# A change to a kernel

A Trainium2 kernel in raw Bass. Each change is traced through the code before it is run; then its result is given, and at the end why.

## The inputs

From the reference program:

~~~python
D_MODEL = 2048
BATCH = 1
SEQ = 256
DEPTH = 1
N_META = 16
NORM_EPS = 1e-6
L2_EPS = 1e-6
GDN_HEADS = 8
GDN_DK = 128
GDN_DV = 128
GDN_CONV = 4
GDN_CHUNK = 64
MLA_HEADS = 8
MLA_Q_LORA = 768
MLA_KV_LORA = 512
MLA_D_NOPE = 128
MLA_D_ROPE = 64
MLA_DV = 128
ROPE_THETA = 10000.0
ATTN_BLOCK = 128
RWKV_HEADS = 16
RWKV_N = 64
RWKV_W = RWKV_HEADS * RWKV_N
RWKV_DECAY_LORA = 64
RWKV_A_LORA = 64
RWKV_G_LORA = 160
RWKV_LN_EPS = 64e-5
RWKV_IN = 3 * RWKV_W + RWKV_DECAY_LORA + RWKV_A_LORA + RWKV_G_LORA
N_BRANCH = 3
BRANCH_W = 1024
N_GROUPS = 4
EXPERTS_PER_GROUP = 8
N_EXPERTS = N_GROUPS * EXPERTS_PER_GROUP
TOP_K = 2
D_EXPERT = 512
MOE_BLOCK = 128
GDN_QK = GDN_HEADS * GDN_DK
GDN_VW = GDN_HEADS * GDN_DV
IN_SPLITS = (GDN_QK, GDN_QK, GDN_VW, GDN_VW, GDN_HEADS, GDN_HEADS,
             MLA_Q_LORA, MLA_KV_LORA, MLA_D_ROPE, RWKV_IN, N_BRANCH * D_MODEL)
D_IN = sum(IN_SPLITS)
kernel_name = 'hybrid_gdn_mla_rwkv7_hmoe'
F32 = jnp.float32
~~~

The reference program's inputs, by name, type and shape:

~~~text
x: float32 [1, 256, 2048]
meta_tokens: float32 [16, 2048]
norm_mix: float32 [1, 2048]
w_in: float32 [1, 2048, 14960]
gdn_conv: float32 [1, 4, 3072]
gdn_a_log: float32 [1, 8]
gdn_dt_bias: float32 [1, 8]
gdn_norm: float32 [1, 128]
mla_q_norm: float32 [1, 768]
mla_w_q_up: float32 [1, 768, 1536]
mla_kv_norm: float32 [1, 512]
mla_w_kv_up: float32 [1, 512, 2048]
rwkv_mu: float32 [1, 3360]
rwkv_w0: float32 [1, 1024]
rwkv_w2: float32 [1, 64, 1024]
rwkv_a0: float32 [1, 1024]
rwkv_a2: float32 [1, 64, 1024]
rwkv_g2: float32 [1, 160, 1024]
rwkv_k_k: float32 [1, 1024]
rwkv_k_a: float32 [1, 1024]
rwkv_r_k: float32 [1, 16, 64]
rwkv_ln_w: float32 [1, 1024]
rwkv_ln_b: float32 [1, 1024]
w_branch: float32 [1, 3, 1024, 2048]
w_out: float32 [1, 2048, 2048]
norm_ffn: float32 [1, 2048]
w_router_group: float32 [1, 2048, 4]
b_router_group: float32 [1, 4]
w_router_expert: float32 [1, 2048, 32]
b_router_expert: float32 [1, 32]
w_exp_gate: float32 [1, 32, 2048, 512]
w_exp_up: float32 [1, 32, 2048, 512]
w_exp_down: float32 [1, 32, 512, 2048]
norm_final: float32 [2048]
~~~

## The kernel

This version passes the check below. Parts that the changes do not touch are left out, as marked.

~~~python
from contextlib import ExitStack
import numpy as np
import concourse.bass as bass
from concourse import mybir
ALU = mybir.AluOpType
ACT = mybir.ActivationFunctionType
AX = mybir.AxisListType
F32 = mybir.dt.float32
I32 = mybir.dt.int32
U32 = mybir.dt.uint32
ds = bass.ds
D, SEQ, META = 2048, 256, 16
# ... lines 13 to 17 left out
KT = D // 128
# ... lines 19 to 26 left out
NE, NG, EPG, DE = 32, 4, 8, 512
CAP = 64
# ... lines 29 to 49 left out
def constants():
# ... lines 51 to 66 left out
    lt = (p % 32)[:, None] < q[None]
# ... lines 68 to 86 left out
    put("iota8", np.tile(np.arange(8)[None], (128, 1)))
    put("iota32", np.tile(np.arange(32)[None], (128, 1)))
# ... lines 89 to 116 left out
N_MERGE = 86
N_OUT = N_MERGE + 72
M_SMALL, M_QKV, M_QUP, M_KVUP, M_Z, M_RKV, M_LORA = 0, 15, 39, 55, 75, 83, 107
M_MERGE = 131
M_OUT = M_MERGE + 96
def uses_with(n):
    if n < N_QUP:
        return n + 1
    if n < N_KVUP:
        return M_QUP + 2 * (n - N_QUP) + 2
    if n < N_Z:
        return M_KVUP + 5 * (n - N_KVUP) + 5
    if n < N_LORA:
        return M_Z + n - N_Z + 1
    if n < N_MERGE:
        return M_LORA + (16 if n == N_LORA else 24)
    if n < N_OUT:
        pair, what = divmod(n - N_MERGE, 3)
        return M_MERGE + 4 * pair + (4, 1, 3)[what]
    return M_OUT + 2 * ((n - N_OUT) // 2) + 2
BRANCHES = (1, 0, 2)
def program(nc, x, meta, par, con, w_in, w_q_up, w_kv_up, w2, a2, g2, w_branch, w_out,
# ... lines 139 to 146 left out
    with ExitStack() as ctx:
        def sem(name):
            return ctx.enter_context(nc.semaphore(name))
        arena = ctx.enter_context(nc.sbuf_tensor("arena", [128, 53200], F32))
        psum = [ctx.enter_context(nc.psum_tensor(f"bank{i}", [128, 512], F32)) for i in range(8)]
        place = [0]
        def view(at, *shape):
            n = int(np.prod(shape))
            a = arena[:, at:at + n]
            if len(shape) == 2:
                a = a.rearrange("p (a b) -> p a b", a=shape[0])
            if len(shape) == 3:
                a = a.rearrange("p (a b c) -> p a b c", a=shape[0], b=shape[1])
            if len(shape) == 4:
                a = a.rearrange("p (a b c d) -> p a b c d", a=shape[0], b=shape[1], c=shape[2])
            return a
# ... lines 163 to 169 left out
        def con_(name, rows=128):
            return CONST[0:rows, CON.at[name]:CON.at[name] + CON.width[name]]
        def par_(name, j=0, rows=128):
            return PARAM[0:rows, PAR.at[name] + j:PAR.at[name] + j + 1]
        ident = con_("ident")
        stats = new(400)
        A_RING = place[0]
        ring = new(4, 2048)
# ... lines 178 to 182 left out
        W0 = place[0]
# ... lines 184 to 231 left out
        wld = [sem(f"weights_loaded{i}") for i in range(4)]
        pdone = sem("products_done")
# ... lines 234 to 281 left out
        def pe_gdn(pe):
# ... lines 283 to 323 left out
            def tokens(c):
                if c:
                    pe.wait_ge(k_tc, c)
                for a in range(2):
                    for h in range(8):
                        at = 256 * a + 128 * (h // 4)
                        mm = pe.matmul(psum[4][32 * (h % 4):32 * (h % 4) + 32, at:at + 128], QK[:, 1 + a, h, C * c:C * c + C],
                                       ident, start=True, stop=True, tile_position=(0, 32 * (h % 4)))
# ... lines 332 to 382 left out
        def act_gdn(act):
# ... lines 384 to 411 left out
            for i in range(17):
# ... lines 413 to 416 left out
                if i:
# ... lines 418 to 420 left out
                    act.activation(RN[:, (i - 1) % 2, :], psum[4 + (i - 1) % 2][:, 0:TP], ACT.Sqrt, bias=con_("eps")).then_inc(l_rt, 1)
# ... lines 422 to 426 left out
            def keep(c):
# ... lines 428 to 431 left out
                for q in range(GQ):
                    act.activation(KD[:, c % 2, q, :], psum[4][:, 128 * q:128 * q + 128], ACT.Copy,
                                   scale=grow(3)[:, 2 * c + q:2 * c + q + 1])
                    act.activation(VB[:, c % 2, q, :], psum[4][:, 256 + 128 * q:384 + 128 * q], ACT.Copy,
                                   scale=grow(0)[:, 2 * c + q:2 * c + q + 1])
                act.drain().then_inc(k_tc, 1)
            keep(0)
            for c in range(NC):
# ... lines 440 to 444 left out
                act.activation(VN.rearrange("p a b -> p (a b)"), psum[6][:, 0:256], ACT.Copy).then_inc(k_vc, 1)
                if c:
                    if c > 1:
                        act.wait_ge(k_oo, c - 1)
                    for q in range(GQ):
                        act.activation(O1[:, q, :], psum[5][:, 256 + 128 * q:384 + 128 * q], ACT.Copy,
                                       scale=grow(5)[:, 2 * c + q:2 * c + q + 1])
# ... lines 452 to 458 left out
            act.activation(stats[:, 40:56], stats[:, 24:40], ACT.Sqrt, scale=1.0 / 128, bias=con_("eps")).then_inc(k_nr, 1)
# ... lines 460 to 477 left out
        def v_gdn(v):
# ... lines 479 to 497 left out
            v.tensor_tensor(GU2, g4.broadcast_to([128, n, C]), con_("m_gt").unsqueeze(1).broadcast_to([128, n, C]), ALU.mult).then_inc(b_g, 1)
# ... lines 499 to 600 left out
        H2 = view(A_RING + 8192, 2, D)
# ... lines 602 to 611 left out
        r_yn, r_yt, r_v1, r_v2, r_y = sem("y_normed"), sem("y_turned"), sem("y_variance"), sem("y_root"), sem("rwkv_output")
        mg_in, mg_done = sem("merge_inputs"), sem("merged")
        xh, h2s = sem("residual_loaded"), sem("residual_added")
# ... lines 615 to 621 left out
        def sp_rest(sp, load):
            load(N_LORA, w2, ring[0:64, N_LORA % 4, 0:BR])
            sp.dma_start(ring[64:128, N_LORA % 4, 0:BR], a2).then_inc(wld[N_LORA % 4], 16)
# ... lines 625 to 627 left out
            def merge_loads(turn, s):
                b = BRANCHES[turn]
                wb = w_branch[b].rearrange("(k p) n -> p k n", p=128)
                for pair in range(4):
# ... lines 632 to 634 left out
                    for j in range(2):
                        load_w(n + 1 + j, win[:, :, IN0_GATE + D * b + at + 128 * j:IN0_GATE + D * b + at + 128 * (j + 1)], 16, 128)
            def load_w(n, src, k, width):
                load(n, src, ring[:, n % 4, :].rearrange("p (k n) -> p k n", k=k))
# ... lines 639 to 654 stand in the diff
        def pe_rest(pe):
            pe.wait_ge(r_lr, 1)
            n = N_LORA
            pe.wait_ge(wld[n % 4], 16 * (n // 4 + 1) + 16)
            m = M_LORA
            for p, rows in ((slice(0, 64), 0), (slice(64, 128), 64)):
                for j in range(8):
                    pe.wait_ge(pev, m - 1)
                    pe.matmul(psum[m % 2][:, 0:T], ring[p, n % 4, 128 * j:128 * (j + 1)], LR[p, 0, PAD:TP],
                              start=True, stop=True, tile_position=(rows, 0)).then_inc(pdone, 1)
# ... lines 665 to 766 left out
            for g in range(2):
                for c in range(4 * g, 4 * g + 4):
                    for h in range(RH):
                        mm = pe.matmul(psum[4 + 2 * g + (h % 4) // 2][half(h), 128 * (c % 4) + 32 * (h // 4):128 * (c % 4) + 32 * (h // 4) + 32],
                                       YD[quad(h), 4 * c + h // 4, :], ident[quad(h), quad(h)], start=True, stop=True,
# ... lines 772 to 780 stand in the diff
                weights1(pe, n + 1)
                w = ring[:, n % 4:n % 4 + 2, :].rearrange("p s (k n) -> p (s k) n", k=8)
                for a in range(2):
                    m = M_OUT + 2 * p + a
                    if m < M_OUT + 2:
                        pe.wait_ge(pev, m - 1)
                    else:
                        pe.wait_ge(h2s, m - 1 - M_OUT)
# ... lines 789 to 794 stand in the diff
        def weights1(eng, n):
            eng.wait_ge(wld[n % 4], 16 * (n // 4 + 1) + (16 if n % 4 == N_LORA % 4 else 0))
        def merge_block(pe, u):
# ... lines 798 to 806 left out
            wb = ring[:, n % 4, :].rearrange("p (k n) -> p k n", k=8)
            dense(pe, m + 1, [(128, SEQ, wb[:, k, 128 * j:128 * (j + 1)], Y[:, b, k, :], k == 0, k == 7) for k in range(8)])
        def merge_evac(act, u):
            m = M_MERGE + 2 * u
            if u >= 2:
# ... lines 812 to 817 stand in the diff
            act.activation(LR[:, 1, PAD:TP], LR[:, 1, PAD:TP], ACT.Sigmoid)
            act.activation(LR[0:32, 2, PAD:TP], LR[0:32, 2, PAD:TP], ACT.Sigmoid)
# ... lines 820 to 822 left out
            for dst, bias in ((SG, "w0"), (RA, "a0")):
# ... lines 824 to 831 left out
            for i in range(8):
                act.wait_ge(r_kss, i + 1)
                act.activation(T3[:, i, :], psum[4 + i % 2][:, 0:TP], ACT.Sqrt, bias=con_("eps")).then_inc(r_krt, 1)
# ... lines 835 to 855 left out
            for c in range(NC):
# ... lines 857 to 859 left out
                act.activation(SR.rearrange("p a b -> p (a b)"), psum[6][:, 0:256], ACT.Copy).then_inc(r_sr, 1)
# ... lines 861 to 864 left out
                act.activation(SK.rearrange("p a b -> p (a b)"), psum[6][:, 256:512], ACT.Copy).then_inc(r_ss, 1)
                if FILL2[c] is not None:
                    merge_evac(act, FILL2[c])
                if c:
                    act.wait_ge(r_yp, c)
                    act.activation(YO[:, c - 1].rearrange("p a b -> p (a b)"), psum[2][:, 0:256], ACT.Copy).then_inc(r_yo, 1)
                if c + 1 < NC:
                    keep(c + 1)
            act.wait_ge(r_v1, 1)
# ... lines 874 to 879 stand in the diff
        def bc(name, n, j=0):
            at = PAR.at[name] + j
            return PARAM[:, at:at + 8].unsqueeze(2).broadcast_to([128, 8, n])
        def v_rest(v):
# ... lines 884 to 930 left out
            for c in range(NC):
                v.wait_ge(r_a, c + 1)
                v.tensor_tensor(AM4[:, c], psum[4 + c % 2][:, :].rearrange("p (q n) -> p q n", q=4),
                                con_("m4").unsqueeze(1).broadcast_to([128, 4, 128]), ALU.mult).then_inc(r_am, 1)
# ... lines 935 to 970 left out
            for g in range(2):
                v.wait_ge(r_yt, g + 1)
                for j in range(2):
                    src = psum[4 + 2 * g + j][:, :].rearrange("p (c q t) -> p q c t", c=4, q=4)
                    dst = YT[:, j:8:2, 128 * g:128 * g + 128].rearrange("p q (c t) -> p q c t", c=4)
                    w = PARAM[:, PAR.at["ln_w"] + j:PAR.at["ln_w"] + 8:2].unsqueeze(2).unsqueeze(3).broadcast_to([128, 4, 4, C])
# ... lines 977 to 980 left out
            v.tensor_tensor(YT, YT, BON, ALU.add)
# ... lines 982 to 989 stand in the diff
                    m = M_OUT + 2 * p + a
                    v.wait_ge(pdone, m + 1)
                    h = H2[:, a, 256 * p:256 * (p + 1)]
                    v.tensor_tensor(h, h, psum[m % 2][:, 0:256], ALU.add).then_inc(h2s, 1)
# ... lines 994 to 996 left out
        def pool_rest(pool):
            pool.wait_ge(k_yd, 4)
            for turn in range(3):
                for j in range(16):
# ... lines 1001 to 1019 left out
                    else:
# ... lines 1021 to 1037 stand in the diff
        I8 = view(A_RS + 140, 2, 8).bitcast(U32)
        F8 = view(A_RS + 156, 2, 4)
        GH_ = view(A_RS + 164, 2, 4)
        E8 = view(A_RS + 172, 2, 8)
        O01 = view(A_RS + 188, 2, 2, NE)
        OS = view(A_RS + 316, 2, NE)
        RKM = view(A_RS + 380, 2, NE + 1)
        VALS = view(A_RS + 446, 2, NE + 1, 3)
        WT = view(A_RS + 644, 2, 2)
        RC = view(A_RS + 648, 8)
        RI = view(A_RS + 656, 4).bitcast(I32)
# ... lines 1049 to 1055 stand in the diff
        SL = view(A_RING + 2048, 256)
        AA = view(A_RING + 2304, 256)
        ATT = view(A_RING + 2560, 2, 128)
# ... lines 1059 to 1071 stand in the diff
        x_t, x_gt, x_sl, x_a, x_tt, x_at = (sem("rows_turned"), sem("rows_turned_kept"), sem("silu_done"), sem("hidden_done"),
                                            sem("hidden_turned"), sem("hidden_turned_kept"))
# ... lines 1074 to 1094 stand in the diff
                            c = 3 * j + part
                            sp.wait_ge(e_used, (r * (NE // 4) + i) * 12 + (c + 1))
                            slot = (c + 1) % 4
                            if part < 2:
                                dst = ering[:, slot, :].rearrange("p (a j n) -> p a j n", a=2, j=8)
                                for a, w in enumerate((e_gate, e_up)):
                                    src = w[ds(i * 4 + j, 1), 1024 * part:1024 * (part + 1), :].rearrange("e (p j) n -> p (e j) n", j=8)
                                    sp.dma_start(dst[:, a], src).then_inc(eld[slot], 16)
                            else:
                                dst = ering[:, slot, :].rearrange("p (k n) -> p k n", k=4)
# ... lines 1105 to 1113 stand in the diff
            sp.wait_ge(z_st, 32)
# ... lines 1115 to 1143 stand in the diff
                at = r * (NE + 1) + n
                pe.wait_ge(x_sel, at + 1)
                pe.wait_ge(x_ig, at + 1)
                for a in range(2):
                    mm = pe.matmul(psum[6][:, 0:3], SEL[:, buf, a, :], VALS[:, a, ds(n, 1), :] if not isinstance(n, int) else VALS[:, a, n, :],
                                   start=a == 0, stop=a == 1)
                mm.then_inc(x_idx, 1)
            def turn(r, n, buf):
                at = r * (NE + 1) + n
                pe.wait_ge(x_g, at * 16 + 16)
                pe.wait_ge(x_gt, at + 1)
# ... lines 1155 to 1161 stand in the diff
                    for j in range(4):
                        b = j % 2
                        at = r * NE + i * 4 + j
                        numbers(r, i * 4 + (j + 1), 1 - b)
                        pe.wait_ge(x_gt, r * (NE + 1) + i * 4 + (j + 2))
                        pe.wait_ge(x_a, at + 1)
                        for h in range(2):
                            c = 3 * j + h
                            pe.wait_ge(eld[(c + 1) % 4], ((r * (NE // 4) + i) * 3 + (c // 4 + 1)) * 32)
# ... lines 1171 to 1176 left out
                            mm.then_inc(e_used, 1)
# ... lines 1178 to 1187 left out
                        pe.wait_ge(eld[(c + 1) % 4], ((r * (NE // 4) + i) * 3 + (c // 4 + 1)) * 32)
                        w = ering[:, (c + 1) % 4, :].rearrange("p (k n) -> p k n", k=4)
                        for q in range(2):
                            for k in range(4):
                                for m in range(2):
                                    mm = pe.matmul(psum[4 + q][64 * m:64 * m + 64, :], ATT[:, k % 2, 64 * (k // 2):64 * (k // 2) + 64],
# ... lines 1194 to 1214 stand in the diff
                at = r * (NE + 1) + n
                act.wait_ge(x_t, at + 2)
                act.wait_ge(e_used, (r * NE + n) * 3 + 1)
# ... lines 1218 to 1224 stand in the diff
                        b = j % 2
                        at = r * NE + i * 4 + j
                        act.wait_ge(e_used, at * 3 + 6)
                        act.wait_ge(x_a, at + 1)
                        act.activation(SL, psum[2 + b][:, 0:256], ACT.Silu).then_inc(x_sl, 1)
                        keep(r, i * 4 + (j + 1), 1 - b)
# ... lines 1231 to 1315 stand in the diff
                at = r * (NE + 1) + n
                for a in range(2):
                    rank = RKM[:, a, n:n + 1] if isinstance(n, int) else RKM[:, a, ds(n, 1)]
                    v.tensor_scalar(SEL[:, buf, a, :], con_("slot"), rank, None, ALU.is_equal)
# ... lines 1320 to 1327 left out
                done = r * NE if isinstance(n, int) else r * NE + n - 1
                v.drain()
# ... lines 1330 to 1337 stand in the diff
                        at = r * NE + i * 4 + j
                        select(r, i * 4 + (j + 1), 1 - b)
# ... lines 1340 to 1343 left out
                        v.wait_ge(e_used, at * 3 + 4)
                        v.tensor_copy(ATT.rearrange("p a b -> p (a b)"), psum[7][:, 0:256]).then_inc(x_at, 1)
                        v.wait_ge(e_used, at * 3 + 7)
                        v.wait_ge(x_sd, at + 1)
                        v.tensor_copy(YS[:, 0:512], psum[4][:, :]).then_inc(x_y1, 1)
# ... lines 1349 to 1373 stand in the diff
                at = r * (NE + 1) + n
                pool.wait_ge(x_ig, at + 2)
# ... lines 1376 to 1382 stand in the diff
                        b = j % 2
                        at = r * NE + i * 4 + j
                        gather(r, i * 4 + (j + 1), 1 - b)
                        pool.wait_ge(x_y1, at + 2)
                        pool.wait_ge(x_y2, at + 2)
                        pool.sem_inc(x_go, 1)
# ... lines 1389 to 1394 stand in the diff
        @block.sync
        def _(sp):
            sp.dma_start(CONST, con).then_inc(ld, 16)
            sp.dma_start(PARAM, par).then_inc(ld, 16)
            sp.dma_start(XM[0:META], meta).then_inc(ld, 16)
            sp.dma_start(XT, x.rearrange("(a p) d -> p a d", a=2)).then_inc(ld, 16)
            win = w_in.rearrange("(k p) n -> p k n", p=128)
            def load(n, src, dst=None, turn=0, need=None):
                if n >= 4:
                    sp.wait_ge(pdone, (uses_with(n - 4) if need is None else need) + 4 * turn)
                sp.dma_start(ring[:, n % 4, :].rearrange("p (k n) -> p k n", k=src.shape[1]) if dst is None else dst,
                             src).then_inc(wld[n % 4], 16)
# ... lines 1407 to 1439 left out
        def dense(pe, m, products, turn=0):
# ... lines 1441 to 1444 left out
            mm.then_inc(pdone, 1)
            return mm
        def weights(eng, n, turn=0):
            eng.wait_ge(wld[n % 4], 16 * (n // 4 + 1) + 16 * turn)
# ... lines 1449 to 1454 left out
        def _(pe):
# ... lines 1456 to 1465 left out
            pe.wait_ge(ht_ready, KT)
# ... lines 1467 to 1471 left out
            for i in range(10):
                pe.wait_ge(s_csq, i + 1)
                b = psum[6 if i < 6 else 7]
                pe.matmul(b[:, 0:T], con_("ones"), SQ[:, i % 2, 0:T], start=i in (0, 6), stop=i in (5, 9)).then_inc(s_csqf, 1)
# ... lines 1476 to 1501 left out
            for i in range(17):
# ... lines 1503 to 1513 left out
                if i >= 1:
# ... lines 1515 to 1521 left out
                    pe.transpose(psum[6][0:META, 256:384], PX[:, i_ % 2, 0:META], ident).then_inc(a_pt, 1)
# ... lines 1523 to 1537 left out
        def evac(act, m, dst, func=ACT.Copy, rows=128, cols=T, turn=0, **kw):
            act.wait_ge(pdone, m + 1 + 4 * turn)
            act.activation(dst, psum[m % 2][0:rows, 0:cols], func, **kw).then_inc(pev, 1)
        @block.scalar
        def _(act):
# ... lines 1543 to 1548 left out
            act.activation(XJ[0:META, :], XM[0:META, :], ACT.Square, accum_out=stats[0:META, 2:3]).then_inc(sq0, 1)
            act.drain()
            act.activation(stats[:, 4:7], stats[:, 0:3], ACT.Sqrt, scale=1.0 / D, bias=con_("eps")).then_inc(rt0, 1)
            for k in range(KT):
                act.wait_ge(ht_t, k + 1)
                act.activation(HT[:, k, :], psum[4 + k % 4][:, 0:T], ACT.Copy, scale=par_("norm_mix", k)).then_inc(ht_ready, 1)
# ... lines 1555 to 1560 left out
            for i in range(10):
                if i >= 2:
                    act.wait_ge(s_csqf, i - 1)
                act.activation(SQ[:, i % 2, 0:T], CQKV[:, i, :], ACT.Square).then_inc(s_csq, 1)
# ... lines 1565 to 1569 left out
            act.activation(RN[:, 0, 0:T], psum[6][:, 0:T], ACT.Sqrt, scale=1.0 / QL, bias=con_("eps")).then_inc(s_crt, 1)
            act.activation(RN[:, 1, 0:T], psum[7][:, 0:T], ACT.Sqrt, scale=1.0 / KVL, bias=con_("eps")).then_inc(s_crt, 1)
# ... lines 1572 to 1582 left out
            for i in range(17):
                if i < 16:
# ... lines 1585 to 1588 left out
                    act.activation(PX[:, i % 2, 0:nk], SS[:, i % 2, 0:nk], ACT.Exp, bias=stats[:, 10 + i % 2:11 + i % 2],
                                   accum_out=stats[:, 12 + i % 2:13 + i % 2]).then_inc(a_ex, 1)
                    if i % 2:
                        evac(act, M_Z + i // 2, ZR[:, i // 2, :], cols=SEQ)
                if i >= 1:
# ... lines 1594 to 1602 left out
                    act.activation(Y[:, 1, h, 128 * a:128 * (a + 1)], psum[7][:, 0:128], ACT.Copy).then_inc(a_oc, 1)
# ... lines 1604 to 1724 left out
~~~

## The check

Each version is built for the chip and then run in the instruction-level simulator with its race detector on. The run must end, and the outputs must be finite and agree with the reference within bounds. A version can fail by a data race, a semaphore race, a deadlock, NaN or inf, wrong values, a read of memory that it has not written, or a refusal by the build. The simulator fills memory that was never written with NaN and refuses most reads of bytes that still belong to an earlier tile. The race detector takes semaphore waits and drains, with what follows from them, as order. Queue order serves between TensorE's matmuls and transposes, except in the row-tile case below; on another engine it does not order a compute instruction's write after an earlier compute instruction's read, whatever the distance. It also counts as data races, when nothing orders them, two engines on one PSUM bank and 32-partition quadrant, reads included; two matmuls from different row tiles of one tiling mode into one bank and quadrant; and two Pool instructions in which different Q7 cores both read or both write the same 16 partitions, the cores being counted from each operand's start partition. A wait on an engine's compute instruction covers its earlier compute instructions. Most reads of SBUF or PSUM bytes last written under another tensor's name are refused, padding included.

## Change 1, to the kernel above

~~~diff
--- before.py
+++ after.py
@@ -639,16 +639,6 @@
             for turn in range(3):
                 for s in range(2):
                     merge_loads(turn, s)
-            wo = w_out.rearrange("(k p) n -> p k n", p=128)
-            for p in range(8):
-                n = N_OUT + 2 * p
-                sp.wait_ge(pdone, uses_with(n - 3))
-                for a in range(2):
-                    sp.dma_start(ring[:, (n + a) % 4, :].rearrange("p (k n) -> p k n", k=8),
-                                 wo[:, 8 * a:8 * a + 8, 256 * p:256 * (p + 1)]).then_inc(wld[(n + a) % 4], 16)
-                if p == 0:
-                    sp.wait_ge(pdone, M_OUT)
-                    sp.dma_start(H2, x.rearrange("(a p) d -> p a d", a=2)).then_inc(xh, 16)
             if STOP == "mix":
                 return
             sp_moe(sp)
@@ -772,9 +762,28 @@
                                        tile_position=(32 * (h % 4), 64 * (h % 2)))
                 mm.then_inc(r_yt, 1)
             pe.wait_ge(r_y, 1)
+            pe.sem_inc(e_used, 2)
             for u in range(32, 48):
                 merge_block(pe, u)
             pe.wait_ge(mg_done, 48)
+            pe.sem_inc(e_used, 1)
+            def turn_sum(p):
+                pe.wait_ge(f_pn, p + 1)
+                if p >= 2:
+                    pe.wait_ge(f_tc, p - 1)
+                for k in range(2):
+                    for a in range(2):
+                        mm = pe.transpose(psum[4 + p % 2][:, 256 * k + 128 * a:256 * k + 128 * a + 128],
+                                          HN[:, a, 256 * p + 128 * k:256 * p + 128 * k + 128], ident)
+                mm.then_inc(f_t, 1)
+            def logits(p):
+                pe.wait_ge(f_tc, p + 1)
+                for a in range(2):
+                    for k in range(2):
+                        mm = pe.matmul(psum[6 + a][:, 0:36], HNT[:, p % 2, k, 128 * a:128 * (a + 1)], WR[:, 2 * p + k, :],
+                                       start=p == 0 and k == 0, stop=p == 7 and k == 1)
+                mm.then_inc(f_lg, 1)
+            pe.wait_ge(f_ld, 80)
             for p in range(8):
                 n = N_OUT + 2 * p
                 weights1(pe, n)
@@ -789,6 +798,13 @@
                     for k in range(KT):
                         mm = pe.matmul(psum[m % 2][:, 0:256], MG[:, k, 128 * a:128 * (a + 1)], w[:, k, :], start=k == 0, stop=k == KT - 1)
                     mm.then_inc(pdone, 1)
+                if p >= 1:
+                    turn_sum(p - 1)
+                if p >= 2:
+                    logits(p - 2)
+            turn_sum(7)
+            logits(6)
+            logits(7)
             if STOP == "mix":
                 return
             pe_moe(pe)
@@ -812,6 +828,13 @@
                 act.wait_ge(mg_done, u - 1)
             evac(act, m, GB[:, u % 2, :], ACT.Sigmoid, cols=SEQ)
             evac(act, m + 1, BB[:, u % 2, :], cols=SEQ)
+        def out_load(act, p):
+            n = N_OUT + 2 * p
+            act.wait_ge(pdone, uses_with(n - 3))
+            for a in range(2):
+                act.dma_start(ring[:, (n + a) % 4, :].rearrange("p (k n) -> p k n", k=8),
+                              w_out.rearrange("(k p) n -> p k n", p=128)[:, 8 * a:8 * a + 8, 256 * p:256 * (p + 1)]
+                              ).then_inc(wld[(n + a) % 4], 16)
         def act_rest(act):
             act.wait_ge(s_lr, 1)
             act.activation(LR[0:64, 0, PAD:TP], LR[0:64, 0, PAD:TP], ACT.Tanh)
@@ -874,6 +897,28 @@
             act.activation(stats[:, 96:128], stats[:, 96:128], ACT.Sqrt, scale=1.0 / 64, bias=con_("rln_eps")).then_inc(r_v2, 1)
             for u in range(32, 48):
                 merge_evac(act, u)
+                if u == 32:
+                    act.wait_ge(r_y, 1)
+                    act.dma_start(FN, norm_ffn.broadcast_to([128, D])).then_inc(f_ld, 16)
+                    act.dma_start(WR[:, :, 0:NG], w_rg.rearrange("(k p) n -> p k n", p=128)).then_inc(f_ld, 16)
+                    act.dma_start(WR[:, :, NG:36], w_re.rearrange("(k p) n -> p k n", p=128)).then_inc(f_ld, 16)
+                    act.dma_start(RB[:, 0:NG], b_rg.broadcast_to([128, NG])).then_inc(f_ld, 16)
+                    act.dma_start(RB[:, NG:36], b_re.broadcast_to([128, NE])).then_inc(f_ld, 16)
+            out_load(act, 0)
+            act.dma_start(H2, x.rearrange("(a p) d -> p a d", a=2)).then_inc(xh, 16)
+            out_load(act, 1)
+            for p in range(8):
+                act.wait_ge(h2s, 2 * p + 2)
+                if p < 6:
+                    out_load(act, p + 2)
+                for a in range(2):
+                    act.activation(psum[2 + a][:, 0:256], H2[:, a, 256 * p:256 * (p + 1)], ACT.Square,
+                                   accum_out=stats[:, 144 + 8 * a + p:145 + 8 * a + p])
+                act.drain().then_inc(f_sq, 1)
+                act.wait_ge(f_t, p + 1)
+                if p >= 2:
+                    act.wait_ge(f_lg, p - 1)
+                act.activation(HNT[:, p % 2], psum[4 + p % 2][:, :].rearrange("p (k t) -> p k t", k=2), ACT.Copy).then_inc(f_tc, 1)
             if STOP == "mix":
                 return
             act_moe(act)
@@ -982,8 +1027,6 @@
             v.drain()
             v.tensor_tensor(BON, YT, RG, ALU.mult)
             v.drain().then_inc(r_y, 1)
-            v.drain()
-            v.sem_inc(e_used, 2)
             v.wait_ge(xh, 16)
             for p in range(8):
                 for a in range(2):
@@ -1021,17 +1064,22 @@
                         pool.tensor_tensor(BB[:, u % 2, :], GB[:, u % 2, :], BB[:, u % 2, :], ALU.mult)
                         pool.drain()
                         pool.tensor_tensor(dst, dst, BB[:, u % 2, :], ALU.add).then_inc(mg_done, 1)
+            pool.wait_ge(f_ld, 80)
+            for p in range(8):
+                pool.wait_ge(h2s, 2 * p + 2)
+                c = slice(256 * p, 256 * (p + 1))
+                pool.tensor_tensor(HN[:, :, c], H2[:, :, c], FN[:, c].unsqueeze(1).broadcast_to([128, 2, 256]), ALU.mult).then_inc(f_pn, 1)
             if STOP == "mix":
                 return
             pool_moe(pool)
         hn_d = dram("normed_tokens", [2 * SEQ, D // 2])
         y_d = dram("expert_rows", [2 * (2 * SEQ + CAP), D // 2])
         HN = view(A_RING + 8192 + 4096, 2, D)
-        HNT = view(A_RING, KT, SEQ)
-        FN = view(A_RING + 4096, D)
-        WR = view(A_RING + 6144, KT, 36)
+        HNT = view(A_RING + 8192 + 8192, 2, 2, SEQ)
+        FN = view(W0, D)
+        WR = view(W0 + D, KT, 36)
+        RB = stats[:, 200:236]
         A_RS = A_RING + 6720
-        RB = view(A_RS, 36)
         LG = view(A_RS + 36, 2, 36)
         G8 = view(A_RS + 108, 2, 8)
         M8 = view(A_RS + 124, 2, 8)
@@ -1049,7 +1097,8 @@
         IF_ = view(A_RS + 660, 4)
         IG = view(A_RS + 664, 2, 2).bitcast(I32)
         SEL = view(A_RS + 668, 2, 2, 128)
-        assert A_RS + 668 + 512 <= A_RING + 8192
+        GE = view(A_RS + 1180, 2, NG, EPG)
+        assert A_RS + 1180 + 64 <= A_RING + 8192
         XG = view(A_RING + 8192 + 4096, 2, 1024)
         YS = view(A_RING + 8192 + 4096 + 2048, 1024)
         XGT = view(A_RING, 2, 8, 128)
@@ -1059,13 +1108,14 @@
         A_E = 53200 - 4 * 8192
         ering = view(A_E, 4, 8192)
         YA = view(A_E, 2, 2, D)
-        NF = view(A_E + 8192, D)
-        OUT = view(A_E + 8192 + 2048, 2, D)
-        OJ = view(A_E + 8192 + 2048 + 4096, D)
+        NF = view(A_RING + 4096, D)
+        OUT = view(A_E + 8192, 2, D)
+        OJ = view(A_E + 8192 + 4096, 2, D)
+        assert W0 + D + KT * 36 <= A_E + 8192
         eld = [sem(f"expert_weights_loaded{i}") for i in range(4)]
         e_used = sem("expert_slots_free")
         f_sq, f_rt, f_hn, f_ld = sem("ffn_squares"), sem("ffn_roots"), sem("ffn_normed"), sem("router_loaded")
-        f_st = sem("normed_stored")
+        f_st, f_pn, f_sr, f_rc = sem("normed_stored"), sem("sum_times_norm"), sem("squares_summed"), sem("ffn_reciprocals")
         f_t, f_tc, f_lg = sem("ffn_turned"), sem("ffn_turned_kept"), sem("logits")
         f_l, f_ex, f_oh, f_rk, f_rd = sem("gate_inputs"), sem("gate_exps"), sem("chosen"), sem("ranks"), sem("rounds_known")
         x_sel, x_idx, x_ig, x_g = sem("rows_selected"), sem("row_numbers"), sem("row_indices"), sem("rows_gathered")
@@ -1074,21 +1124,14 @@
         x_sd = sem("result_rows_in_memory")
         x_go = sem("indirect_dma_issued")
         x_y1, x_y2, x_s, x_end = sem("result_kept_low"), sem("result_kept_high"), sem("result_scattered"), sem("rounds_done")
-        z_ld, z_sq, z_rt, z_out, z_st = sem("results_loaded"), sem("final_squares"), sem("final_roots"), sem("final_normed"), sem("stored")
+        z_nf, z_sm = sem("final_norm_loaded"), sem("results_added")
+        z_ld = [sem(f"results_loaded{a}") for a in range(2)]
+        z_rt, z_out, z_st = sem("final_roots"), sem("final_normed"), sem("stored")
         def rounds(eng):
             eng.wait_ge(f_rd, 1)
             return eng.value_load(RI[0:1, 0:1], min_val=1, max_val=SEQ // CAP)
         def sp_moe(sp):
-            sp.wait_ge(pdone, M_OUT + 16)
-            sp.dma_start(FN, norm_ffn.broadcast_to([128, D])).then_inc(f_ld, 16)
-            sp.dma_start(WR[:, :, 0:NG], w_rg.rearrange("(k p) n -> p k n", p=128)).then_inc(f_ld, 16)
-            sp.dma_start(WR[:, :, NG:36], w_re.rearrange("(k p) n -> p k n", p=128)).then_inc(f_ld, 16)
-            sp.dma_start(RB[:, 0:NG], b_rg.broadcast_to([128, NG])).then_inc(f_ld, 16)
-            sp.dma_start(RB[:, NG:36], b_re.broadcast_to([128, NE])).then_inc(f_ld, 16)
-            sp.wait_ge(f_hn, 1)
-            sp.dma_start(hn_d.rearrange("(a p h) n -> p a (h n)", a=2, p=128), HN).then_inc(f_st, 16)
-            n_rounds = rounds(sp)
-            with sp.Fori(0, n_rounds) as r:
+            def one_round(r):
                 with sp.Fori(0, NE // 4) as i:
                     for j in range(4):
                         for part in range(3):
@@ -1105,9 +1148,13 @@
                                 src = e_down[ds(i * 4 + j, 1), :, :].rearrange("e (k p) n -> p (e k) n", p=128)
                                 for a in range(2):
                                     sp.dma_start(dst[:, 2 * a:2 * a + 2], src[:, 2 * a:2 * a + 2]).then_inc(eld[slot], 16)
+            one_round(0)
+            n_rounds = rounds(sp)
+            with sp.If(n_rounds > 1), sp.Fori(1, n_rounds) as r:
+                one_round(r)
             sp.wait_ge(x_end, 1)
-            sp.dma_start(YA, y_d[0:4 * SEQ].rearrange("(a p k h) n -> p a k (h n)", a=2, p=128, k=2)).then_inc(z_ld, 16)
-            sp.dma_start(NF, norm_final.broadcast_to([128, D])).then_inc(z_ld, 16)
+            for a in range(2):
+                sp.dma_start(YA[:, a], y_d[0:4 * SEQ].rearrange("(a p k h) n -> p a k (h n)", a=2, p=128, k=2)[:, a]).then_inc(z_ld[a], 16)
             for a in range(2):
                 sp.wait_ge(z_out, a + 1)
                 sp.dma_start(out[128 * a:128 * (a + 1)], OUT[:, a]).then_inc(z_st, 16)
@@ -1115,29 +1162,12 @@
         def pe_moe(pe):
             pe.drain()
             pe.sem_inc(e_used, 1)
-            pe.wait_ge(f_hn, 1)
-            for k in range(KT):
-                if k >= 4:
-                    pe.wait_ge(f_tc, k - 3)
-                else:
-                    pe.wait_ge(h2s, 16)
-                for a in range(2):
-                    mm = pe.transpose(psum[k % 4][:, 128 * a:128 * (a + 1)], HN[:, a, 128 * k:128 * (k + 1)], ident)
-                mm.then_inc(f_t, 1)
-            pe.wait_ge(f_tc, KT)
-            pe.wait_ge(f_ld, 80)
-            for a in range(2):
-                for k in range(KT):
-                    mm = pe.matmul(psum[6][:, 64 * a:64 * a + 36], HNT[:, k, 128 * a:128 * (a + 1)], WR[:, k, :],
-                                   start=k == 0, stop=k == KT - 1)
-            mm.then_inc(f_lg, 1)
             pe.wait_ge(f_oh, 1)
-            pe.matmul(psum[7][:, 0:32], con_("lt"), OS[:, 0], start=True, stop=True)
-            pe.matmul(psum[7][:, 32:64], con_("ones"), OS[:, 0], start=True, stop=False)
-            pe.matmul(psum[7][:, 32:64], con_("lt"), OS[:, 1], start=False, stop=True)
-            pe.matmul(psum[7][:, 64:96], con_("ones"), OS[:, 0], start=True, stop=False)
-            pe.matmul(psum[7][:, 64:96], con_("ones"), OS[:, 1], start=False, stop=True).then_inc(f_rk, 1)
-            n_rounds = rounds(pe)
+            pe.matmul(psum[5][:, 0:32], con_("lt"), OS[:, 0], start=True, stop=True)
+            pe.matmul(psum[5][:, 32:64], con_("ones"), OS[:, 0], start=True, stop=False)
+            pe.matmul(psum[5][:, 32:64], con_("lt"), OS[:, 1], start=False, stop=True)
+            pe.matmul(psum[5][:, 64:96], con_("ones"), OS[:, 0], start=True, stop=False)
+            pe.matmul(psum[5][:, 64:96], con_("ones"), OS[:, 1], start=False, stop=True).then_inc(f_rk, 1)
             for s, by in ((x_t, 1), (x_tt, 1)):
                 pe.sem_inc(s, by)
             def numbers(r, n, buf):
@@ -1155,7 +1185,7 @@
                 for j in range(8):
                     mm = pe.transpose(psum[j // 4][:, 128 * (j % 4):128 * (j % 4) + 128], XG[:, buf, j:1024:8], ident)
                 mm.then_inc(x_t, 1)
-            with pe.Fori(0, n_rounds) as r:
+            def one_round(r):
                 numbers(r, 0, 0)
                 turn(r, 0, 0)
                 with pe.Fori(0, NE // 4) as i:
@@ -1194,21 +1224,25 @@
                                                    w[:, k, 1024 * m + 512 * q:1024 * m + 512 * (q + 1)], start=k == 0, stop=k == 3,
                                                    tile_position=(0, 64 * m), skip_group_check=True)
                         mm.then_inc(e_used, 1)
+            one_round(0)
+            n_rounds = rounds(pe)
+            with pe.If(n_rounds > 1), pe.Fori(1, n_rounds) as r:
+                one_round(r)
         def act_moe(act):
-            act.wait_ge(h2s, 16)
+            act.wait_ge(f_sr, 1)
+            act.activation(stats[:, 132:134], stats[:, 130:132], ACT.Sqrt, scale=1.0 / D, bias=con_("eps")).then_inc(f_rt, 1)
+            act.wait_ge(f_rc, 1)
+            act.wait_ge(f_t, 8)
             for a in range(2):
-                act.activation(HN[:, a, :], H2[:, a, :], ACT.Square, accum_out=stats[:, 130 + a:131 + a])
-            act.drain()
-            act.activation(stats[:, 132:134], stats[:, 130:132], ACT.Sqrt, scale=1.0 / D, bias=con_("eps")).then_inc(f_rt, 1)
-            for k in range(KT):
-                act.wait_ge(f_t, k + 1)
-                act.activation(HNT[:, k, :], psum[k % 4][:, 0:SEQ], ACT.Copy).then_inc(f_tc, 1)
+                act.activation(HN[:, a, :], HN[:, a, :], ACT.Copy, scale=stats[:, 132 + a:133 + a])
+                act.drain()
+                act.dma_start(hn_d.rearrange("(a p h) n -> p a (h n)", a=2, p=128)[:, a], HN[:, a]).then_inc(f_st, 16)
+            act.dma_start(NF, norm_final.broadcast_to([128, D])).then_inc(z_nf, 16)
             act.wait_ge(f_l, 1)
             for a in range(2):
                 act.activation(GH_[:, a, :], LG[:, a, 0:NG], ACT.Exp, bias=F8[:, a, 1:2], accum_out=F8[:, a, 2:3])
                 act.activation(F8[:, a, 3:4], F8[:, a, 3:4], ACT.Exp)
             act.drain().then_inc(f_ex, 1)
-            n_rounds = rounds(act)
             for s, by in ((x_gt, 1), (x_y2, 1),):
                 act.sem_inc(s, by)
             def keep(r, n, buf):
@@ -1218,7 +1252,7 @@
                 for a in range(2):
                     act.activation(XGT[:, buf, 4 * a:4 * a + 4, :].rearrange("p a b -> p (a b)"), psum[a][:, :], ACT.Copy)
                 act.drain().then_inc(x_gt, 1)
-            with act.Fori(0, n_rounds) as r:
+            def one_round(r):
                 keep(r, 0, 0)
                 with act.Fori(0, NE // 4) as i:
                     for j in range(4):
@@ -1231,85 +1265,92 @@
                         act.wait_ge(e_used, at * 3 + 7)
                         act.wait_ge(x_sd, at + 1)
                         act.activation(YS[:, 512:1024], psum[5][:, :], ACT.Copy).then_inc(x_y2, 1)
-            act.wait_ge(z_sq, 1)
-            act.activation(stats[:, 142:144], stats[:, 140:142], ACT.Sqrt, scale=1.0 / D, bias=con_("eps")).then_inc(z_rt, 1)
+            one_round(0)
+            n_rounds = rounds(act)
+            with act.If(n_rounds > 1), act.Fori(1, n_rounds) as r:
+                one_round(r)
+            for a in range(2):
+                act.wait_ge(z_sm, a + 1)
+                act.activation(OJ[:, a, :], OUT[:, a, :], ACT.Square, accum_out=stats[:, 140 + a:141 + a])
+                act.drain()
+                act.activation(stats[:, 142 + a:143 + a], stats[:, 140 + a:141 + a], ACT.Sqrt, scale=1.0 / D, bias=con_("eps")).then_inc(z_rt, 1)
         def v_moe(v):
+            v.memset(G8, -3e38)
+            v.memset(RKM, -1e4)
+            v.memset(VALS, 1.0)
+            v.wait_ge(f_sq, 8)
+            v.tensor_reduce(stats[:, 130:132].unsqueeze(2), stats[:, 144:160].rearrange("p (a n) -> p a n", a=2), AX.X, ALU.add)
+            v.drain().then_inc(f_sr, 1)
             v.wait_ge(f_rt, 1)
             v.reciprocal(stats[:, 132:134], stats[:, 132:134])
-            v.wait_ge(f_ld, 80)
-            v.drain()
+            v.drain().then_inc(f_rc, 1)
+            v.wait_ge(f_lg, 8)
             for a in range(2):
-                v.scalar_tensor_tensor(HN[:, a, :], H2[:, a, :], stats[:, 132 + a:133 + a], FN, ALU.mult, ALU.mult)
-            v.drain().then_inc(f_hn, 1)
-            v.memset(G8, -3e38)
-            v.wait_ge(f_lg, 1)
-            v.tensor_tensor(LG, psum[6][:, 0:128].rearrange("p (a n) -> p a n", a=2)[:, :, 0:36],
-                            RB.unsqueeze(1).broadcast_to([128, 2, 36]), ALU.add)
+                v.scalar_tensor_tensor(LG[:, a, :], psum[6 + a][:, 0:36], stats[:, 132 + a:133 + a], RB, ALU.mult, ALU.add)
             v.drain()
             v.tensor_copy(G8[:, :, 0:NG], LG[:, :, 0:NG])
             v.drain()
             for a in range(2):
                 v.max(M8[:, a, :], G8[:, a, :])
+            v.drain()
+            for a in range(2):
+                v.max_index(I8[:, a, :], M8[:, a, :], G8[:, a, :])
+            v.tensor_scalar(F8[:, :, 1:2], M8[:, :, 0:1], -1.0, None, ALU.mult)
+            v.drain()
+            v.tensor_copy(F8[:, :, 0:1], I8[:, :, 0:1])
+            v.drain()
+            v.tensor_tensor(GH_, con_("iota8")[:, 0:NG].unsqueeze(1).broadcast_to([128, 2, NG]),
+                            F8[:, :, 0:1].broadcast_to([128, 2, NG]), ALU.is_equal)
+            v.drain()
+            v.tensor_tensor(GE, LG[:, :, NG:36].rearrange("p a (g e) -> p a g e", g=NG),
+                            GH_.unsqueeze(3).broadcast_to([128, 2, NG, EPG]), ALU.mult)
+            v.drain()
+            v.tensor_reduce(E8.unsqueeze(3), GE.rearrange("p a g e -> p a e g"), AX.X, ALU.add)
+            v.drain()
+            for a in range(2):
+                v.max(M8[:, a, :], E8[:, a, :])
+            v.drain()
+            for a in range(2):
+                v.max_index(I8[:, a, :], M8[:, a, :], E8[:, a, :])
+            v.tensor_tensor(F8[:, :, 3:4], M8[:, :, 1:2], M8[:, :, 0:1], ALU.subtract)
+            v.tensor_scalar(F8[:, :, 0:1], F8[:, :, 0:1], float(EPG), None, ALU.mult)
+            v.drain()
+            v.tensor_copy(G8[:, :, 0:2], I8[:, :, 0:2])
+            v.drain()
+            v.tensor_tensor(G8[:, :, 0:2], G8[:, :, 0:2], F8[:, :, 0:1].broadcast_to([128, 2, 2]), ALU.add)
+            v.drain()
+            v.tensor_tensor(O01, con_("iota32").unsqueeze(1).unsqueeze(1).broadcast_to([128, 2, 2, NE]),
+                            G8[:, :, 0:2].unsqueeze(3).broadcast_to([128, 2, 2, NE]), ALU.is_equal)
+            v.drain()
+            v.tensor_tensor(OS, O01[:, :, 0, :], O01[:, :, 1, :], ALU.add)
+            v.drain().then_inc(f_oh, 1)
+            v.nop().then_inc(f_l, 1)
+            tok = con_("tok2").unsqueeze(2).broadcast_to([128, 2, NE])
+            v.tensor_copy(VALS[:, :, 0:NE, 0], tok)
+            v.scalar_tensor_tensor(VALS[:, :, 0:NE, 1], tok, 2.0, O01[:, :, 1, :], ALU.mult, ALU.add)
+            v.wait_ge(f_rk, 1)
+            v.scalar_tensor_tensor(RKM[:, :, 0:NE], OS, 1e4, psum[5][:, 0:64].rearrange("p (a n) -> p a n", a=2), ALU.mult, ALU.add)
+            v.drain()
+            v.tensor_scalar(RKM[:, :, 0:NE], RKM[:, :, 0:NE], -1e4, None, ALU.add)
+            v.drain()
+            def after_routing():
+                v.wait_ge(f_ex, 1)
+                v.tensor_scalar(F8[:, :, 0:1], F8[:, :, 3:4], 1.0, None, ALU.add)
                 v.drain()
-                v.max_index(I8[:, a, :], M8[:, a, :], G8[:, a, :])
-                v.tensor_scalar(F8[:, a, 1:2], M8[:, a, 0:1], -1.0, None, ALU.mult)
+                v.tensor_tensor(F8[:, :, 0:1], F8[:, :, 0:1], F8[:, :, 2:3], ALU.mult)
                 v.drain()
-                v.tensor_copy(F8[:, a, 0:1], I8[:, a, 0:1])
+                v.reciprocal(WT[:, :, 0:1], F8[:, :, 0:1])
                 v.drain()
-                v.tensor_scalar(GH_[:, a, :], con_("iota8")[:, 0:NG], F8[:, a, 0:1], None, ALU.is_equal)
+                v.tensor_tensor(WT[:, :, 1:2], WT[:, :, 0:1], F8[:, :, 3:4], ALU.mult)
+                v.tensor_reduce(RC[:, 0:1], psum[5][:, 64:96], AX.X, ALU.max)
                 v.drain()
-                v.tensor_scalar(E8[:, a, :], LG[:, a, NG:NG + 8], GH_[:, a, 0:1], None, ALU.mult)
-                for g in range(1, NG):
+                v.tensor_scalar(RC[:, 1:2], RC[:, 0:1], float(CAP), 1.0, ALU.is_gt, ALU.add)
+                for t in range(2, SEQ // CAP):
                     v.drain()
-                    v.scalar_tensor_tensor(E8[:, a, :], LG[:, a, NG + 8 * g:NG + 8 * g + 8], GH_[:, a, g:g + 1], E8[:, a, :], ALU.mult, ALU.add)
+                    v.scalar_tensor_tensor(RC[:, 1:2], RC[:, 0:1], float(t * CAP), RC[:, 1:2], ALU.is_gt, ALU.add)
                 v.drain()
-                v.max(M8[:, a, :], E8[:, a, :])
-                v.drain()
-                v.max_index(I8[:, a, :], M8[:, a, :], E8[:, a, :])
-                v.tensor_tensor(F8[:, a, 3:4], M8[:, a, 1:2], M8[:, a, 0:1], ALU.subtract)
-                v.drain()
-                v.tensor_copy(G8[:, a, 0:2], I8[:, a, 0:2])
-                v.drain()
-                v.tensor_scalar(F8[:, a, 0:1], F8[:, a, 0:1], float(EPG), None, ALU.mult)
-                v.drain()
-                v.tensor_scalar(G8[:, a, 0:2], G8[:, a, 0:2], F8[:, a, 0:1], None, ALU.add)
-                v.drain()
-                for c in range(2):
-                    v.tensor_scalar(O01[:, a, c, :], con_("iota32"), G8[:, a, c:c + 1], None, ALU.is_equal)
-                v.drain()
-                v.tensor_tensor(OS[:, a, :], O01[:, a, 0, :], O01[:, a, 1, :], ALU.add)
-            v.drain().then_inc(f_l, 1)
-            v.nop().then_inc(f_oh, 1)
-            v.memset(RKM, -1e4)
-            v.memset(VALS, 1.0)
-            v.wait_ge(f_rk, 1)
-            v.wait_ge(f_ex, 1)
-            v.drain()
-            for a in range(2):
-                tok = con_("tok2")[:, a:a + 1]
-                v.scalar_tensor_tensor(RKM[:, a, 0:NE], OS[:, a, :], 1e4, psum[7][:, 32 * a:32 * a + 32], ALU.mult, ALU.add)
-                v.tensor_scalar(VALS[:, a, 0:NE, 0], VALS[:, a, 0:NE, 0], tok, None, ALU.mult)
-                v.tensor_scalar(VALS[:, a, 0:NE, 1], O01[:, a, 1, :], tok, None, ALU.add)
-                v.drain()
-                v.tensor_scalar(VALS[:, a, 0:NE, 1], VALS[:, a, 0:NE, 1], tok, None, ALU.add)
-                v.tensor_scalar(RKM[:, a, 0:NE], RKM[:, a, 0:NE], -1e4, None, ALU.add)
-                v.tensor_scalar(F8[:, a, 0:1], F8[:, a, 3:4], 1.0, None, ALU.add)
-                v.drain()
-                v.tensor_tensor(F8[:, a, 0:1], F8[:, a, 0:1], F8[:, a, 2:3], ALU.mult)
-                v.drain()
-                v.reciprocal(WT[:, a, 0:1], F8[:, a, 0:1])
-                v.drain()
-                v.tensor_tensor(WT[:, a, 1:2], WT[:, a, 0:1], F8[:, a, 3:4], ALU.mult)
-            v.tensor_reduce(RC[:, 0:1], psum[7][:, 64:96], AX.X, ALU.max)
-            v.drain()
-            v.tensor_scalar(RC[:, 1:2], RC[:, 0:1], float(CAP), 1.0, ALU.is_gt, ALU.add)
-            for t in range(2, SEQ // CAP):
-                v.drain()
-                v.scalar_tensor_tensor(RC[:, 1:2], RC[:, 0:1], float(t * CAP), RC[:, 1:2], ALU.is_gt, ALU.add)
-            v.drain()
-            v.tensor_copy(RI[:, 0:1], RC[:, 1:2])
-            v.drain().then_inc(f_rd, 1)
-            n_rounds = rounds(v)
+                v.tensor_copy(RI[:, 0:1], RC[:, 1:2])
+                v.drain().then_inc(f_rd, 1)
             for s, by in ((x_ig, 1), (x_a, 1), (x_at, 1), (x_y1, 1),):
                 v.sem_inc(s, by)
             def select(r, n, buf):
@@ -1330,8 +1371,10 @@
                 v.wait_ge(x_sd, done + 1)
                 v.tensor_copy(IG[:, buf, :], IF_[:, 0:2])
                 v.drain().then_inc(x_ig, 1)
-            with v.Fori(0, n_rounds) as r:
+            def one_round(r):
                 select(r, 0, 0)
+                if isinstance(r, int):
+                    after_routing()
                 with v.Fori(0, NE // 4) as i:
                     for j in range(4):
                         b = j % 2
@@ -1349,25 +1392,24 @@
                 v.wait_ge(x_idx, r * (NE + 1) + (NE + 1))
                 v.tensor_scalar(RKM, RKM, -float(CAP), None, ALU.add)
                 v.drain()
-            v.wait_ge(z_ld, 32)
+            one_round(0)
+            n_rounds = rounds(v)
+            with v.If(n_rounds > 1), v.Fori(1, n_rounds) as r:
+                one_round(r)
+            v.wait_ge(z_nf, 16)
             for a in range(2):
+                v.wait_ge(z_ld[a], 16)
                 v.scalar_tensor_tensor(OUT[:, a, :], YA[:, a, 0, :], WT[:, a, 0:1], H2[:, a, :], ALU.mult, ALU.add)
                 v.drain()
                 v.scalar_tensor_tensor(OUT[:, a, :], YA[:, a, 1, :], WT[:, a, 1:2], OUT[:, a, :], ALU.mult, ALU.add)
+                v.drain().then_inc(z_sm, 1)
+            for a in range(2):
+                v.wait_ge(z_rt, a + 1)
+                v.reciprocal(stats[:, 142 + a:143 + a], stats[:, 142 + a:143 + a])
                 v.drain()
-                v.tensor_tensor_reduce(OJ, OUT[:, a, :], OUT[:, a, :], 1.0, 0.0, ALU.mult, ALU.add, stats[:, 140 + a:141 + a])
-                v.drain()
-            v.nop().then_inc(z_sq, 1)
-            v.wait_ge(z_rt, 1)
-            v.reciprocal(stats[:, 142:144], stats[:, 142:144])
-            v.drain()
-            for a in range(2):
                 v.scalar_tensor_tensor(OUT[:, a, :], OUT[:, a, :], stats[:, 142 + a:143 + a], NF, ALU.mult, ALU.mult).then_inc(z_out, 1)
         def pool_moe(pool):
-            pool.drain()
-            pool.sem_inc(e_used, 1)
-            pool.wait_ge(f_st, 16)
-            n_rounds = rounds(pool)
+            pool.wait_ge(f_st, 32)
             for s, by in ((x_sd, 1),):
                 pool.sem_inc(s, by)
             def gather(r, n, buf):
@@ -1376,7 +1418,7 @@
                 pool.wait_ge(x_t, r * (NE + 1) + n if not isinstance(n, int) else r * (NE + 1) + 1)
                 pool.sem_inc(x_go, 1)
                 pool.indirect_dma_start(XG[:, buf, :], None, hn_d, bass.IndirectOffsetOnAxis(IG[:, buf, 0:1].bitcast(U32), 0)).then_inc(x_g, 16)
-            with pool.Fori(0, n_rounds) as r:
+            def one_round(r):
                 gather(r, 0, 0)
                 with pool.Fori(0, NE // 4) as i:
                     for j in range(4):
@@ -1389,6 +1431,10 @@
                         pool.indirect_dma_start(y_d, bass.IndirectOffsetOnAxis(IG[:, b, 1:2].bitcast(U32), 0), YS, None).then_inc(x_s, 16)
                         pool.wait_ge(x_s, at * 16 + 16)
                         pool.sem_inc(x_sd, 1)
+            one_round(0)
+            n_rounds = rounds(pool)
+            with pool.If(n_rounds > 1), pool.Fori(1, n_rounds) as r:
+                one_round(r)
             pool.sem_inc(x_end, 1)
         block = ctx.enter_context(nc.Block())
         STOP = program.stop
~~~

### Trace

1. Hunks in order.
   - SP loses the `w_out` and H2 loads.
   - PE adds `e_used` 2 after `r_y` and 1 after `mg_done` 48, plus `turn_sum` (banks 4/5) and `logits` (banks 6/7).
   - ACT gains `out_load`, router loads, squares into banks 2/3, and copies to HNT.
   - V loses its `e_used` increment. Pool makes HN per column block.
   - Views move: HNT, FN, WR, RB, NF, OUT, OJ; GE is added. Semaphores are added.
   - SP, PE, ACT, V and Pool run `one_round(0)` and then a guarded loop from 1.
   - V's routing is batched. ACT scales and stores HN. The final norm's squares move to ACT.

2. `out_load` reuse of the ring. For p=0, n=158 and slots are 2,3. `uses_with(155)`: divmod(69,3) = (23,0), giving M_MERGE+96 = M_OUT, and slot 154 needs only M_MERGE+91. For p=1, n=160 and `uses_with(157)` is M_OUT-1. For p=2, n=162 and `uses_with(159)` is M_OUT+2, the two products of p=0. For p=7, n=172 and `uses_with(169)` is M_OUT+12, the products through p=5. Each slot is finished before its overwrite. The `wld` increments stay 16 per load, so `weights1` keeps its counts.

3. H2's load follows `out_load(act, 0)`, so it still comes after pdone M_OUT. V waits `xh` 16. No order is lost there.

4. Can ACT and PE block each other?
   - ACT issues loads 0 and 1 first. At p=0 it waits h2s 2, loads p=2, and waits f_t 1.
   - `turn_sum(0)` runs after PE's products of p=1, whose weights are issued. It needs f_pn 1, which Pool gives after h2s 2.
   - `logits(0)` comes at PE p=2 and needs f_tc 1.
   - At ACT p=3, it loads 5, waits f_t 4 (PE p=4, load issued at ACT p=2), and needs f_lg 2 from `logits(1)` at PE p=3.
   - At ACT p=7 it waits f_t 8 and f_lg 6. PE ran `logits(5)` at p=7 and then `turn_sum(7)`, which needs f_tc 6. All are reachable, so no cycle is found.

5. Banks 4/5: `turn_sum(p)` waits f_tc p-1, the copy of p-2 from the same bank. HNT has two buffers. ACT waits f_lg p-1, so `logits(p-2)` has read its buffer. Earlier V reads of banks 4 to 7 precede `r_y`. Banks 0/1 keep the h2s waits.

6. Banks 6/7 accumulate across p. `start=p == 0 and k == 0` sets the flag once per bank. Each `a` has a bank of its own, so no second start clears the other sum. V reads after f_lg 8.

7. ACT Square writes fp32 to banks 2/3. The PSUM page allows 4-byte writes from ScalarE. PE does not touch these banks until the expert rounds, after f_oh, which V reaches past `f_sq` 8. The sixteen accumulators are at stats 144+8a+p and a drain precedes f_sq, so the 2 by 8 reduction is right. Whether older code uses those columns is left out.

8. Is the norm still right? HN = H2·FN is multiplied by WR, then the logits are scaled by the reciprocal root per token partition and RB is added. That factor commutes with the sum over D. RB, WR and FN are written under f_ld 80. PE waits it and V follows through f_lg; Pool waits it directly.

9. ACT scales HN in place only after f_t 8, which covers PE's transposes and, through f_pn, Pool's writes. Drain then DMA, 16 each, meets Pool's `f_st` 32 before XG overwrites HN. The reciprocal is drained before f_rc.

10. `e_used`: 2+1+1 = 4, the old base. PE's earlier reads are covered because r_y follows both r_yt increments. The third increment follows mg_done 48, which implies PE's products, ACT's copies and Pool's adds. The fourth follows a drain, hence WR's last read; f_pn 8 covers FN. SP waits 1, 2, 3, 4 for slots 1, 2, 3, 0. The slots start at 28624, 36816, 45008 and 20432. FN and WR end at or below 28624 by the assert, so slot 1 does not cover them.

11. SP can now load slots 1 and 2 before the merge is done, where f_hn and then f_rd held it before. Does MG, Y, GB or BB lie there? And do HN, HNT at A_RING+16384 or FN at W0 meet MG during the output products? Those addresses are left out, so this remains the risk without a printed fault.

12. V's early memsets of G8, RKM, VALS lie in ring slot 3. V's last addition waited pdone M_OUT+16, so those weights are read. GE: 1180+64 = 1244, and 6720+1244 = 7964 < 8192. NF at 4096 to 6144 clears ATT's end at 2816 and A_RS.

13. Routing operands. GE is 2×4×8, with GH_ broadcast over e. The reduction reads a,e,g and writes E8 as 2×8×1. O01 has three free dims, within the 4-D layout the SBUF page gives. M8, I8, G8 and F8 each have a drain between write and read. F8[0] is multiplied by 8 and then drained before the sum. VALS[1] = 2·tok+O01, equal to the removed two additions. RKM = OS·1e4 + rank − 1e4, unchanged; column NE keeps −1e4.

14. Bank 5 for ranks: PE passed f_tc 8, so ACT's copies are read. V reads columns 64:96 in `after_routing`, before it makes hidden and turned data for expert 0. The down product needs that ATT; its exact wait is left out, but the data path goes through V's later copy.

15. ACT's exps wait f_l, after V has drained its GH_ and F8 uses. V waits f_ex after `select(0, 0, 0)`; ACT's exps precede its first `keep`, so nothing blocks. RI is written, drained and signalled in round 0; every `rounds` call waits f_rd.

16. `one_round(0)` with integer r gives the same counts as the former first trip; r=1 starts at 33 for at and 96 for loads. `isinstance(r, int)` holds only in the first. WT is kept for the end.

17. End: YA takes slot 0, OUT and OJ take slot 1 exactly (4096+4096). `x_end` follows every scatter. Per half: z_ld[a], two sums, drain, z_sm; ACT squares, drains, roots; V waits z_rt a+1 before overwriting OUT[a]. stats 142 and 143 are separate bytes. SP stores after z_out.

18. No fault follows from the printed lines. The riskiest new access is the early write of the expert slots and HN beside live merge data. Its order is closed by `pe.wait_ge(r_y, 1)` and `pe.wait_ge(mg_done, 48)`, though the addresses are not printed. The forecast is a pass, with an overlay race as the main alternative.

Verdict before the run: it passes the check (chance of passing: 73 in 100).

### Result

The version passed the check.

## Why change 1 passed

A near version failed with a semaphore race:

~~~text
SemaphoreRace: Pool (I-11288) increments semaphore 206:expert_slots_free from 2 to 3 and is not ordered after SP (I-11592)'s wait for it >= 1, which can be met by DVE (I-10516) (incremented it to 2) and also by this update: on hardware the wait may pass after either.
~~~

From that version to this one (the hunks that bear on the fault; 7 others are left out):

~~~diff
--- before.py
+++ after.py
@@ -763,7 +763,9 @@
                 mm.then_inc(r_yt, 1)
             pe.wait_ge(r_y, 1)
+            pe.sem_inc(e_used, 2)
             for u in range(32, 48):
                 merge_block(pe, u)
             pe.wait_ge(mg_done, 48)
+            pe.sem_inc(e_used, 1)
             def turn_sum(p):
                 pe.wait_ge(f_pn, p + 1)
@@ -1026,6 +1028,4 @@
             v.tensor_tensor(BON, YT, RG, ALU.mult)
             v.drain().then_inc(r_y, 1)
-            v.drain()
-            v.sem_inc(e_used, 2)
             v.wait_ge(xh, 16)
             for p in range(8):
@@ -1065,6 +1065,4 @@
                         pool.drain()
                         pool.tensor_tensor(dst, dst, BB[:, u % 2, :], ALU.add).then_inc(mg_done, 1)
-            pool.drain()
-            pool.sem_inc(e_used, 1)
             pool.wait_ge(f_ld, 80)
             for p in range(8):
~~~

The fragile place is the counter `e_used`, which frees the four expert slots. SP no longer waits for `f_hn` before `sp.wait_ge(e_used, ...)`, so these waits can stand early, while the counter is still rising.

In the near version V ran `v.sem_inc(e_used, 2)` and Pool ran `pool.sem_inc(e_used, 1)`. The message names that pair: SP's wait for >= 1 could be met by the DVE update or by the Pool update to 3, and nothing ordered the Pool update after the wait or after the DVE update. This rule comes from the message.

In this version PE alone raises `e_used`: 2 after `pe.wait_ge(r_y, 1)`, 1 after `pe.wait_ge(mg_done, 48)`, 1 after `pe.drain()`, then its matmuls. One stream makes the values 2, 3, 4 in a fixed order, so each threshold has one update that first reaches it. The two waits stand in for the removed drains: `r_y` follows V's drain, and `mg_done` 48 comes from Pool's last addition.

The kernel before the change also had three incrementing engines. There `sp.wait_ge(f_hn, 1)` put V's 2 ahead of SP's waits, and `f_rd`, through `f_rk`, put PE's 1 ahead. Only Pool's increment was left, for the threshold 4.

On a chip. No chip run of this version is shown, and a pass in the simulator leaves that open.

The trace in hindsight. The forecast was right. Step 10 came closest: it added 2+1+1 = 4 and tied each increment to what it frees. It did not ask which engine's increment could meet SP's waits once `f_hn` was gone, which is the fault the near version shows. The ring thresholds M_OUT, M_OUT-1, M_OUT+2 and M_OUT+12, the slot starts 28624, 36816, 45008 and 20432, and the counts 33 and 96 all hold. Step 11 and the closing step left the overlay of slots 1 and 2, HN, HNT and FN on merge data open, because those addresses are left out. The simulator's pass settles that doubt for the simulated run. Step 14 also rested partly on a left-out wait.

To carry over. When a change removes a wait that stood before waits on a counter raised by several engines, check for each threshold which increments could meet it first. Here, moving the increments onto one engine, behind waits for the others' work, kept that unique.
